# A change to a kernel

A Trainium2 kernel in raw Bass. Each change is traced through the code before it is run; then its result is given, and at the end why.

## The inputs

From the reference program:

~~~python
D_MODEL = 1024
BATCH = 1
SEQ = 512
DEPTH = 1
DEC_BATCH = 8
DEC_SEQ = 1
PAST_LEN = 1024
PAGE_SIZE = 128
MIX_WIDTH = D_MODEL
H_M = 4
MIX_M = MIX_WIDTH // 2
DH_M = MIX_M // H_M
H_A = 4
MIX_A = MIX_WIDTH - MIX_M
DH_A = MIX_A // H_A
H_IDX = 4
D_IDX = 64
TOPK_MAX = 256
N_MEM = 256
H_C = 4
DH_C = D_MODEL // H_C
D_FF = ((8 * D_MODEL // 3 + 127) // 128) * 128
CONV_W = 3
CHUNK = 128
Q_BLOCK = 128
ROPE_THETA = 10000.0
EPS = 1e-6
N_IN = 4 * MIX_M + 2 * H_M + 3 * MIX_A + H_IDX * D_IDX + D_IDX + H_IDX
kernel_name = 'hymba_mlstm_dsa_memxattn_convffn_step'
~~~

The reference program's inputs, by name, type and shape:

~~~text
x_prompt: float32 [1, 512, 1024]
x_sample: float32 [8, 1, 1024]
mem_prompt: float32 [1, 256, 1024]
cache_k: float32 [1, 80, 128, 4, 128]
cache_v: float32 [1, 80, 128, 4, 128]
cache_idx_k: float32 [1, 80, 128, 64]
cache_mem_k: float32 [1, 8, 256, 4, 256]
cache_mem_v: float32 [1, 8, 256, 4, 256]
state_mlstm_c: float32 [1, 8, 4, 128, 128]
state_mlstm_n: float32 [1, 8, 4, 128]
state_mlstm_m: float32 [1, 8, 4]
state_conv: float32 [1, 8, 2, 5632]
page_table: int32 [8, 8]
norm_mix: float32 [1, 1024]
w_in: float32 [1, 1024, 3916]
b_if: float32 [1, 8]
mlstm_norm: float32 [1, 512]
q_norm: float32 [1, 128]
k_norm: float32 [1, 128]
w_out: float32 [1, 1024, 1024]
norm_cross: float32 [1, 1024]
norm_mem: float32 [1, 1024]
w_cq: float32 [1, 1024, 1024]
w_ck: float32 [1, 1024, 1024]
w_cv: float32 [1, 1024, 1024]
w_co: float32 [1, 1024, 1024]
cq_norm: float32 [1, 256]
ck_norm: float32 [1, 256]
norm_ffn: float32 [1, 1024]
w_up: float32 [1, 1024, 5632]
conv_w: float32 [1, 3, 5632]
conv_b: float32 [1, 5632]
w_down: float32 [1, 2816, 1024]
~~~

## The kernel

This version passes the check below. Parts that the changes do not touch are left out, as marked.

~~~python
import numpy as np
from contextlib import ExitStack
import concourse.bass as bass
from concourse import mybir
F32 = mybir.dt.float32
F32R = mybir.dt.float32r
I32 = mybir.dt.int32
U32 = mybir.dt.uint32
ALU = mybir.AluOpType
ACT = mybir.ActivationFunctionType
AX = mybir.AxisListType.X
P = 128
D = 1024
KT = D // P
SEQ = 512
NTT = SEQ // P
B = 8
T = SEQ + B
HALF = T // 2
H = 4
DH = 128
MIX = H * DH
D_IDX = 64
N_MISC = H * D_IDX + D_IDX + H + 2 * H
# ... lines 25 to 27 left out
NPG = 8
PAST = NPG * PAGE
TOPK_P = 128
TOPK_S = 256
# ... lines 32 to 53 left out
def build(nc, A, O, last_stage=99):
    with ExitStack() as ctx:
# ... lines 56 to 71 left out
        ident = sb("ident", [P, P])
        ones = sb("ones", [P, P])
# ... lines 74 to 77 left out
        own = sb("own", [B, H, B])
# ... lines 79 to 92 left out
        ptw = sb("ptw", [B * NPG, 1], I32)
        pidx = sb("pidx", [B * NPG, 4], U32)
        ptr = sb("ptr", [B, NPG], I32)
        G_MIX, G_CROSS, G_MEM, G_FFN, G_CQ, G_ML, G_CB = 0, 8, 16, 24, 32, 34, 38
        R0 = cursor[0]
        def reg(name, shape, at, dt=F32):
            return nc.alloc_sbuf_tensor_at(name, shape, dt, offset=R0 + 4 * at)
# ... lines 100 to 113 left out
        srow = reg("srow", [2 * B, SEQ + 8], 32624)
        svals = reg("svals", [2 * B, 2, TOPK_S], 33144)
        sidx = reg("sidx", [2 * B, TOPK_S], 33656, U32)
        rowf = reg("rowf", [B, TOPK_S], 33912)
        maskf = reg("maskf", [B, TOPK_S], 34168)
# ... lines 119 to 125 stand in the diff
        mss = reg("mss", [P, 2], 34752)
        row_ss = tiny[:, 112:117]
        mem_in = reg("mem_in", [P, 2, D], 30048)
        mk_t = reg("mk_t", [P, 2, D], 16576)
        mv_t = reg("mv_t", [P, 2, D], 18656)
# ... lines 131 to 140 stand in the diff
        dv_junk = reg("dv_junk", [P, D], 13456)
        xs_n = reg("xs_n", [P, KT, B], 14496)
        z_i = reg("z_i", [P, 3, T], 4160)
        m_tok = reg("m_tok", [P, NTT, N_MISC], 5720)
        ms_tok = reg("ms_tok", [B, N_MISC], 7048)
        m_rot = reg("m_rot", [P, NTT, 3 * P], 8320)
        ms_rot = reg("ms_rot", [B, 3 * P], 9856)
        m_tmp = reg("m_tmp", [P, 2, 5 * D_IDX], 10240)
# ... lines 149 to 163 left out
        bank_full = [sem(f"bank{b}_full") for b in range(4)]
        bank_read = [sem(f"bank{b}_read") for b in range(4)]
        BANKS = [TA, TB, XA, XB]
        filled, taken = [0] * 4, [0] * 4
        def pe_bank(pe, b):
            if filled[b]:
                pe.wait_ge(bank_read[b], filled[b])
            filled[b] += 1
            return BANKS[b]
        def rd_bank(eng, b):
            taken[b] += 1
            eng.wait_ge(bank_full[b], taken[b])
            return BANKS[b]
# ... lines 177 to 181 left out
        def S(ins, s=None):
            signal(nc.scalar, ins, a_step if s is None else s)
        def V(ins, s=None):
            signal(nc.vector, ins, v_step if s is None else s)
# ... lines 186 to 189 left out
        def pe_product(s, out, m, kt, hi, lo, first=True, last=True, k0=0, ks=None):
            for k in ks or range(kt):
                for j, (w, x) in enumerate(((whi, hi), (whi, lo), (wlo, hi))):
# ... lines 193 to 198 left out
        def pe_sumsq(pe, stage, k, squares, width):
            pe.wait_ge(sq_ready, KT * stage + k + 1)
            w = width // 2
            for half in range(2):
                bank = pe_bank(pe, half) if k == 0 else BANKS[half]
                ins = nc.tensor.matmul(bank[:, 0:w], ones[:], squares[:, k % 2, half * w:(half + 1) * w],
# ... lines 205 to 213 left out
        def vec_norm(dve, stage, src, r, g0, h, width, lo=None):
            hi, lo = (ahi, alo) if lo is None else lo
            dve.wait_ge(rstd_ready, stage + 1)
            for k in range(KT + 1):
# ... lines 218 to 220 left out
                    nc.vector.scalar_tensor_tensor(h[:, k % 2, 0:width], src[:, k, 0:width], gains[:, g0 + k:g0 + k + 1],
                                                   r[:, 0:width], ALU.mult, ALU.mult).then_inc(hs_ready, 1)
                if k:
# ... lines 224 to 232 stand in the diff
        for g, first in (("aq", 12), ("ak", 16)):
            for h in range(H):
# ... lines 235 to 247 left out
        ROT = 5 * D_IDX
# ... lines 249 to 255 left out
            V(nc.vector.tensor_tensor(out[:, :, 0], t1[:, :, 0], t2[:, :, 0], ALU.subtract))
            return nc.vector.tensor_tensor(out[:, :, 1], t1[:, :, 1], t2[:, :, 1], ALU.add)
# ... lines 258 to 268 stand in the diff
        def pe_misc(pe):
            tile_ready(pe, "iq1")
            tile_ready(pe, "ikw")
            r = D_IDX + 3 * H
            for tt in range(NTT + 1):
                w = P if tt < NTT else B
                bank = pe_bank(pe, tt % 2)
                for f, rows in ((0, P), (1, P), (2, r)):
                    m = nc.tensor.transpose(bank[0:w, f * P:f * P + rows], z_i[0:rows, f, tt * P:tt * P + w],
                                            ident[0:rows, 0:rows])
                m.then_inc(bank_full[tt % 2], 1)
        def pe_idx_back(pe):
            pe.wait_ge(m_rot_ready, NTT + 1)
            for f in range(3):
                bank = pe_bank(pe, f % 2)
                for tt in range(NTT):
                    m = nc.tensor.transpose(bank[:, tt * P:(tt + 1) * P], m_rot[:, tt, f * P:(f + 1) * P], ident[:])
# ... lines 286 to 296 stand in the diff
            n = (qt + 1) * P
            for h in range(H):
                r = D_IDX * (h % 2)
                nc.tensor.matmul(pe_bank(pe, h % 2)[:, 0:n], iqT[r:r + D_IDX, h // 2, qt * P:(qt + 1) * P],
# ... lines 301 to 326 stand in the diff
        def pe_turn(pe, name):
            tile_ready(pe, name)
            n = TI[name]
            z = z_a[:, n - 3] if n < 15 else z_m[:, n - 15]
            if name[:2] != "mq":
                bank = pe_bank(pe, 0)
                for tt in range(NTT):
                    m = nc.tensor.transpose(bank[:, tt * P:(tt + 1) * P], z[:, tt * P:(tt + 1) * P], ident[:])
                m.then_inc(bank_full[0], 1)
            if name[:2] != "mv":
                i = 0 if name[:2] == "mk" else 1
                nc.tensor.transpose(pe_bank(pe, i)[0:B, 0:P], z[:, SEQ:T], ident[:]).then_inc(bank_full[i], 1)
        def pe_back(pe, g, h):
            j = H * g + h
            pe.wait_ge(rt_ready, j + 1)
            bank = pe_bank(pe, 0)
            for tt in range(NTT):
                m = nc.tensor.transpose(bank[:, tt * P:(tt + 1) * P], rt[:, j % 2, tt, :], ident[:])
            m.then_inc(bank_full[0], 1)
        def pe_back_s(pe, g):
            pe.wait_ge(rs_ready, g + 1)
            bank = pe_bank(pe, 1)
            src = sw if g == 0 else s_tok[:, 0, :]
            for h in range(H):
                m = nc.tensor.transpose(bank[:, h * B:(h + 1) * B], src[:, h * DH:(h + 1) * DH], ident[0:B, 0:B])
            m.then_inc(bank_full[1], 1)
        def act_misc(act):
            for tt in range(NTT + 1):
                bank = rd_bank(act, tt % 2)
                dst, w = (m_tok[:, tt, :], P) if tt < NTT else (ms_tok[:], B)
                S(nc.scalar.copy(dst, bank[0:w, 0:N_MISC]), bank_read[tt % 2])
            act.sem_inc(misc_tok, 1)
        def act_gates(act):
            act.wait_ge(gate_abs, 1)
            S(nc.scalar.activation(tiny[:, 0:20], tiny[:, 0:20], ACT.Exp))
            S(nc.scalar.activation(tiny[:, 0:20], tiny[:, 0:20], ACT.Ln, bias=ones[:, 0:1]), gate_ln)
        def act_idx_back(act):
            for f in range(3):
# ... lines 365 to 372 stand in the diff
        def act_idx_score(act, qt):
            n = (qt + 1) * P
            for h in range(H):
                j = 4 * (qt - 1) + h
                bank = rd_bank(act, h % 2)
                if j >= 2:
                    act.wait_ge(rl_used, j - 1)
# ... lines 380 to 399 stand in the diff
            act.wait_ge(sem_in, k)
            S(nc.scalar.activation(x, x, ACT.Ln, bias=epsc[0:x.shape[0]], scale=1.0 / n))
            S(nc.scalar.activation(x, x, ACT.Exp, scale=-0.5), sem_out)
        def act_turn(act, name):
            g, h = name[:2], int(name[2])
            if g in ("aq", "ak"):
                j = h + (H if g == "ak" else 0)
                if j:
                    act.wait_ge(rt_ready, j)
                if j == H:
                    act.wait_ge(rs_ready, 1)
            dst = {"aq": rw[:, 0], "ak": rw[:, 0], "av": av_tok[:, :, h * DH:(h + 1) * DH],
                   "mk": mk_tok[:, :, h * DH:(h + 1) * DH], "mv": mv_tok[:, :, h * DH:(h + 1) * DH]}.get(g)
            if dst is not None:
                bank = rd_bank(act, 0)
                if g in ("aq", "ak"):
                    S(nc.scalar.activation(rw[:, 1], bank[:].rearrange("p (t d) -> p t d", t=NTT), ACT.Square), head_sq)
# ... lines 417 to 422 left out
            if g in ("aq", "ak"):
                act.sem_inc(heads_turned, 1)
# ... lines 425 to 427 left out
        def act_norm_head(act, j):
            k = jn(j // H, j % H) + 1
            act_rms_small(act, tiny[:, 20:24], DH, head_ss, k, head_rstd)
        def act_back(act, g, h):
# ... lines 432 to 434 left out
            act.sem_inc(back_ready, 1)
# ... lines 436 to 443 left out
        def vec_misc(dve):
            v = nc.vector
            dve.wait_ge(misc_tok, 1)
            dve.wait_ge(consts_in, 16 * 18)
            for tt in range(NTT + 1):
                prompt = tt < NTT
                x, rot, w = (m_tok[:, tt], m_rot[:, tt], P) if prompt else (ms_tok[:], ms_rot[:], B)
                tab = rope_i[:, tt] if prompt else rope_is[:]
                cos, sin = (tab[:, a].unsqueeze(1).to_broadcast([w, 5, D_IDX // 2]) for a in range(2))
                V(rope(halves(x[:, 0:ROT], 5), halves(m_tmp[0:w, 0], 5), halves(m_tmp[0:w, 1], 5),
                       halves(rot[:, 0:ROT], 5), cos, sin))
                V(v.tensor_copy(rot[:, ROT:ROT + D_IDX], rot[:, H * D_IDX:ROT]), m_rot_ready)
                if prompt:
                    V(v.tensor_copy(iw_tok[:, tt], x[:, ROT:ROT + H]))
                V(v.tensor_tensor(gt[0:w, tt], x[:, ROT + H:N_MISC], bif[0:w], ALU.add))
# ... lines 459 to 466 stand in the diff
            V(nc.vector.scalar_tensor_tensor(f, f, 0.0, tiny[:, 0:20].rearrange("p (t h) -> p t h", h=H), ALU.min,
                                             ALU.subtract))
        def vec_new_score(dve):
            v = nc.vector
            t = rw[0:B, 2].rearrange("b t d -> b (t d)")[:, 0:256]
            V(v.tensor_tensor(t.rearrange("b (h d) -> b h d", h=H), ms_rot[:, 0:256].rearrange("b (h d) -> b h d", h=H),
                              ms_rot[:, 256:320].unsqueeze(1).to_broadcast([B, H, D_IDX]), ALU.mult))
            V(v.tensor_reduce(tiny[0:B, 96:100], t.rearrange("b (h d) -> b h d", h=H), AX, ALU.add))
            V(v.scalar_tensor_tensor(tiny[0:B, 100:104], tiny[0:B, 96:100], 0.0, ms_tok[:, ROT:ROT + H], ALU.max, ALU.mult))
            V(v.tensor_reduce(tiny[0:B, 41:42], tiny[0:B, 100:104], AX, ALU.add))
# ... lines 477 to 480 left out
        def vec_idx_score(dve, qt):
# ... lines 482 to 484 left out
            for h in range(H):
                dve.wait_ge(rl_ready, 4 * (qt - 1) + h + 1)
                w = iw_tok[:, qt, h:h + 1]
                if h == 0:
                    V(v.tensor_scalar(acc, tk[:, 2 + h % 2, 0:n], w, None, ALU.mult), rl_used)
                else:
                    V(v.scalar_tensor_tensor(acc, tk[:, 2 + h % 2, 0:n], w, acc, ALU.mult, ALU.add), rl_used)
            V(v.tensor_tensor(acc[:, qt * P:n], acc[:, qt * P:n], negm[:], ALU.add))
        def vec_idx_sel(dve, qt):
            v = nc.vector
            n = (qt + 1) * P
            acc = tk[:, qt % 2, 0:n]
            take_rounds(acc, tiny[:, 24:32], TOPK_P // 8)
# ... lines 498 to 512 stand in the diff
            row = srow[:, 0:SEQ + 1]
            if rounds_done[0] == 0:
                dve.wait_ge(srow_ready, 1)
                V(v.memset(srow[0:B, SEQ:SEQ + 1], TAKEN))
            for r in range(rounds_done[0], rounds_done[0] + n):
                m8 = svals[:, 0, r * 8:(r + 1) * 8]
                V(v.max(m8, row))
                V(v.max_index(sidx[:, r * 8:(r + 1) * 8], m8, row))
                V(v.match_replace(row, m8, row, TAKEN))
            rounds_done[0] += n
        def pe_sidx_merge(pe):
            pe.wait_ge(halves_ready, 1)
            nc.tensor.matmul(pe_bank(pe, 2)[0:B, 0:2 * TOPK_S], ident[0:2 * B, B:2 * B],
                             svals[:].rearrange("b a k -> b (a k)"), start=True, stop=True).then_inc(bank_full[2], 1)
        def vec_sidx_halves(dve):
            vec_rounds(dve, TOPK_S // 8 - rounds_done[0])
            V(nc.vector.tensor_copy(svals[:, 1], sidx[:]), halves_ready)
        def vec_sidx_merge(dve):
            v = nc.vector
            b = srow[0:B, 0:2 * TOPK_S]
            V(v.tensor_copy(b, rd_bank(dve, 2)[0:B, 0:2 * TOPK_S]), bank_read[2])
            dve.wait_ge(sv_stored, 16)
            V(v.tensor_tensor(maskf[:], svals[0:B, 0], srow[0:B, 0:TOPK_S][:, ::-1], ALU.is_ge))
            V(v.tensor_scalar(b[:, TOPK_S:], b[:, TOPK_S:], float(SEQ), None, ALU.add))
            V(v.tensor_tensor(rowf[:], svals[0:B, 1], srow[0:B, TOPK_S:2 * TOPK_S][:, ::-1], ALU.subtract))
            V(v.tensor_tensor(rowf[:], rowf[:], maskf[:], ALU.mult))
            V(v.tensor_tensor(rowf[:], rowf[:], srow[0:B, TOPK_S:2 * TOPK_S][:, ::-1], ALU.add))
            V(v.tensor_reduce(tiny[0:B, 40:41], rowf[:], AX, ALU.max))
            V(v.tensor_scalar(tiny[0:B, 40:41], tiny[0:B, 40:41], float(PAST), NEG, ALU.is_lt, ALU.mult))
            V(v.tensor_scalar(maskf[:], rowf[:], float(PAST), NEG, ALU.is_ge, ALU.mult))
            V(v.tensor_scalar(rowf[:], rowf[:], float(PAST - 1), None, ALU.min))
        def vec_sidx_lookup(dve, p0, p1):
# ... lines 545 to 558 left out
        def vec_norm_rope(dve, x, t1, t2, out, gain, tab, rstd_col, ready_s, j, w):
            v = nc.vector
            dve.wait_ge(head_rstd, j + 1)
            V(v.tensor_tensor(x, x, rstd_col.unsqueeze(2).to_broadcast([w, 4, DH]), ALU.mult))
            V(v.tensor_tensor(x, x, gain[0:w].unsqueeze(1).to_broadcast([w, 4, DH]), ALU.mult))
            spl = lambda y: y.rearrange("p t (a d) -> p t a d", a=2)
            V(rope(spl(x), spl(t1), spl(t2), spl(out), tab[0], tab[1]), ready_s)
        def vec_head_sum(dve, g, h):
            dve.wait_ge(heads_turned, H * g + h + 1)
            V(nc.vector.tensor_reduce(tiny[:, 20:24], rw[:, 1], AX, ALU.add), head_ss)
        def vec_head(dve, g, h):
# ... lines 570 to 575 left out
            vec_norm_rope(dve, rw[:, 0], rw[:, 1], rw[:, 2], rt[:, j % 2], (qg, kg)[g], tab, tiny[:, 20:24], rt_ready,
                          jn(g, h), P)
        def vec_head_s(dve, g):
            x = (sw[:] if g == 0 else s_tok[:, 0, :]).rearrange("b (h d) -> b h d", h=H)
            V(nc.vector.tensor_tensor(rw[0:B, 1], x, x, ALU.mult))
            V(nc.vector.tensor_reduce(tiny[0:B, 20:24], rw[0:B, 1], AX, ALU.add), head_ss)
            tab = [rope_ms[:, a].unsqueeze(1).to_broadcast([B, 4, DH // 2]) for a in range(2)]
            vec_norm_rope(dve, x, rw[0:B, 1], rw[0:B, 2], x, (qg, kg)[g], tab, tiny[0:B, 20:24], rs_ready, jn(g, H), B)
        def jn(g, h):
            return (H + 1) * g + h
        def pe_hooks(pe, n, q):
            for step in HOOKS.get((n, q), ()):
                what, _, arg = step.partition(":")
                if what == "misc":
                    pe_misc(pe)
                elif what == "idx_back":
                    pe_idx_back(pe)
                elif what == "idx_score":
# ... lines 594 to 599 stand in the diff
                    pe_att(pe, int(arg))
                elif what == "ml_prep":
                    pe_ml_prep(pe)
                elif what == "turn":
                    pe_turn(pe, arg)
                elif what == "back":
                    pe_back(pe, ("aq", "ak").index(arg[:2]), int(arg[2]))
                elif what == "back_s":
                    pe_back_s(pe, ("aq", "ak").index(arg))
        def act_hooks(act, n, q):
            for step in HOOKS.get((n, q), ()):
                what, _, arg = step.partition(":")
                if what == "misc":
                    act_misc(act)
                    act_gates(act)
                elif what == "idx_back":
                    act_idx_back(act)
                elif what == "idx_score":
# ... lines 618 to 623 stand in the diff
                    act_att(act, int(arg))
                elif what == "ml_prep":
                    act_ml_prep(act)
                elif what == "turn":
                    act_turn(act, arg)
                elif what == "norm":
                    act_norm_head(act, H * ("aq", "ak").index(arg[:2]) + int(arg[2]))
                elif what == "back":
                    act_back(act, ("aq", "ak").index(arg[:2]), int(arg[2]))
                elif what == "head_s":
                    act_rms_small(act, tiny[0:B, 20:24], DH, head_ss, jn(("aq", "ak").index(arg), H) + 1, head_rstd)
                elif what == "back_s":
                    act_back_s(act, ("aq", "ak").index(arg))
        def vec_hooks(dve, n, q):
            for step in HOOKS.get((n, q), ()):
                what, _, arg = step.partition(":")
                if what == "misc":
                    vec_misc(dve)
                    vec_gates(dve)
# ... lines 643 to 650 stand in the diff
                    vec_att(dve, int(arg))
                elif what == "ml_prep":
                    vec_ml_prep(dve)
                elif what == "idx_sel":
                    vec_idx_sel(dve, int(arg))
                elif what == "turn" and arg[:2] in ("aq", "ak"):
                    vec_head_sum(dve, ("aq", "ak").index(arg[:2]), int(arg[2]))
                elif what == "norm":
                    vec_head(dve, ("aq", "ak").index(arg[:2]), int(arg[2]))
                elif what == "head_s":
                    vec_head_s(dve, ("aq", "ak").index(arg))
        def pool_hooks(pool, n):
            c = {2: 0, 8: 1, 10: 2, 12: 3}.get(n)
            if c is not None:
# ... lines 665 to 671 stand in the diff
         ya_ready, dn_ready, rden_ready, qkn_ready, ab_ready, arow_ready, mrow_ready, mb_ready, em_ready, md_ready, dd_ready, wd_ready, nd_done,
         wv_ready, h_ready, hsq_ready, hrs_ready, sig_exp, ym_ready, n_ready, qm_ready, cs_in, sc_in,
         y_hi, y_lo, sst_ready, sx_a, sx_b, shs_ready) = (sem(x) for x in (
# ... lines 675 to 701 left out
        def sp_weights(sp, t):
            s = t % 2
            w = A[("w_ck", "w_cv", "w_out")[t // 8]][0].rearrange("(k p) c -> p k c", p=P)
# ... lines 705 to 711 stand in the diff
                act.wait_ge(x_in_s, 16 * (NTT + 2))
            S(nc.scalar.activation(PJ[1], mem_in[:, t].rearrange("p (a b) -> p a b", a=2), ACT.Square, accum_out=mss[:, t:t + 1]))
            if t == 1:
# ... lines 715 to 720 left out
        def pe_mem_in(pe):
# ... lines 722 to 724 left out
            for k in range(KT):
                for mt in range(2):
                    m = nc.tensor.transpose(mem_area(k)[:, mt * P:(mt + 1) * P], mem_in[:, mt, k * P:(k + 1) * P], ident[:])
# ... lines 728 to 769 left out
        def pe_att(pe, i):
            if 0 <= i - 1 < N_ATT:
# ... lines 772 to 776 left out
                m.then_inc(bank_full[0], 1)
            if i < N_ATT:
# ... lines 779 to 781 left out
                nc.tensor.matmul(pe_bank(pe, 2 + i % 2)[:, 0:(qt + 1) * P], z_a[:, h, qt * P:(qt + 1) * P],
                                 z_a[:, H + h, 0:(qt + 1) * P], start=True, stop=True).then_inc(bank_full[2 + i % 2], 1)
# ... lines 784 to 792 left out
        def act_att(act, i):
            if 0 <= i - 1 < N_ATT:
# ... lines 795 to 800 left out
                act.sem_inc(p_turned, 1)
# ... lines 802 to 832 left out
        sp = reg("sp_row", [HB, 2 * P + 1], 24544)[:]
        def pe_satt_rows(pe):
            pe.wait_ge(rows_found, 1)
# ... lines 836 to 840 left out
            m.then_inc(bank_full[2], 1)
# ... lines 842 to 848 left out
        def pool_satt(pool):
            def gather(cache, b):
# ... lines 851 to 880 left out
        def vec_satt_k(dve, b):
# ... lines 882 to 885 left out
            dve.sem_inc(k_used, 2)
        def vec_satt_sum(dve, b):
# ... lines 888 to 891 left out
            dve.sem_inc(sx_a, 1)
        def pe_satt_soft(pe):
# ... lines 894 to 898 left out
            nc.tensor.matmul(bank[0:HB, 2 * P:2 * P + 1], own[:].rearrange("r h b -> r (h b)"), tiny[0:B, 40:41],
                             start=False, stop=True).then_inc(bank_full[2], 1)
        def pe_satt_turn(pe):
# ... lines 902 to 905 left out
            nc.tensor.matmul(bank[:, 2 * HB:3 * HB], aw[0:HB, 1, 0:P], ident[0:HB, 0:HB], start=True,
                             stop=True).then_inc(bank_full[3], 1)
# ... lines 908 to 910 left out
        def vec_satt_soft(dve):
# ... lines 912 to 920 left out
            dve.sem_inc(spT_ready, 1)
# ... lines 922 to 937 left out
        def act_satt_v(act):
            act.wait_ge(v_used, B)
            S(nc.scalar.copy(S64[:, 0:HB], BANKS[1][:, 0:HB]), bank_read[1])
            act.sem_inc(satt_act, 1)
# ... lines 942 to 961 left out
        def pe_ml_prep(pe):
# ... lines 963 to 967 left out
            m.then_inc(bank_full[2], 1)
            pe.wait_ge(ab_ready, 1)
            for i in range(2):
# ... lines 971 to 973 left out
                m.then_inc(bank_full[0], 1)
        def act_ml_prep(act):
            for i in range(2):
                S(nc.scalar.copy(rows[:, i], rd_bank(act, 0)[0:H, :]), bank_read[0])
            act.sem_inc(arow_ready, 1)
# ... lines 979 to 987 left out
        def pe_ml_rows(pe, h):
            pe.wait_ge(mrow_ready, 1)
            for i, r in enumerate((2, 1)):
                nc.tensor.matmul(pe_bank(pe, i)[:], rowsel[0:H, h, :], rows[:, r], start=True,
                                 stop=True).then_inc(bank_full[i], 1)
# ... lines 993 to 1001 left out
        def pe_ml_score(pe, h, st):
            n = SEQ - st * P
            nc.tensor.matmul(pe_bank(pe, 2 + st % 2)[:, 0:n], z_m[:, H + h, st * P:(st + 1) * P],
                             z_m[:, h, st * P:SEQ], start=True, stop=True).then_inc(bank_full[2 + st % 2], 1)
# ... lines 1006 to 1015 left out
        def pe_ml(pe, h):
# ... lines 1017 to 1032 left out
            m.then_inc(bank_full[0], 1)
# ... lines 1034 to 1037 left out
            m.then_inc(bank_full[1], 1)
# ... lines 1039 to 1042 left out
            nc.tensor.matmul(pe_bank(pe, 0)[:], ones[:], hsq[:], start=True, stop=True).then_inc(bank_full[0], 1)
        def act_ml_m(act):
            S(nc.scalar.copy(mb[:], rd_bank(act, 0)[:]), bank_read[0])
            act.sem_inc(mb_ready, 1)
        def act_ml_em(act):
            S(nc.scalar.activation(em[:], rd_bank(act, 1)[:], ACT.Exp, scale=-1.0), bank_read[1])
            act.sem_inc(em_ready, 1)
        def act_ml(act, h):
# ... lines 1051 to 1057 left out
            for st in range(NTT):
# ... lines 1059 to 1065 left out
                act.sem_inc(dd_ready, 1)
# ... lines 1067 to 1093 left out
        def vec_ml(dve, h):
# ... lines 1095 to 1097 left out
            for st in range(NTT):
# ... lines 1099 to 1102 left out
                dve.sem_inc(wd_ready, 1)
# ... lines 1104 to 1150 left out
        def pe_mls(pe):
            pe.wait_ge(qm_ready, 1)
            nc.tensor.matmul(pe_bank(pe, 2)[:, 0:4 * HB], ones[0:B, :], qm[:].rearrange("r q h b -> r (q h b)"),
                             start=True, stop=True).then_inc(bank_full[2], 1)
            for b in range(B):
                for i in range(2):
                    nc.tensor.matmul(pe_bank(pe, 2 + i)[:], rowsel[:, b, :], s_tok[:, 1 + i, :], start=True,
                                     stop=True).then_inc(bank_full[2 + i], 1)
# ... lines 1159 to 1163 left out
            nc.tensor.matmul(pe_bank(pe, 0)[:, 0:HB], ones[:], sx[:, 1], start=True, stop=True).then_inc(bank_full[0], 1)
# ... lines 1165 to 1245 left out
        def vec_key_norm(dve):
# ... lines 1247 to 1251 left out
            dve.sem_inc(mk_ready, 1)
# ... lines 1253 to 1285 left out
        def act_mixers(act):
# ... lines 1287 to 1311 left out
            act.sem_inc(mix_stored, 1)
# ... lines 1313 to 1320 left out
        def vec_mixers(dve):
# ... lines 1322 to 1339 left out
            dve.sem_inc(ya_ready, 1)
# ... lines 1341 to 1401 left out
        def sp_stream(sp, stage, start=0):
# ... lines 1403 to 1525 left out
        def pe_turn_in(pe, k0, k1):
            pe.wait_ge(x_in_s, 16 * (NTT + 1) + 16 * 6)
            if k0 == 0:
# ... lines 1529 to 1531 left out
                m.then_inc(bank_full[2], 1)
            for k in range(k0, k1):
# ... lines 1534 to 1536 left out
                m.then_inc(bank_full[3 - k % 2], 1)
# ... lines 1538 to 1544 left out
        def vec_mem_keys(dve, f0, f1):
            v = nc.vector
            for f in range(f0, f1):
                V(v.tensor_scalar(mkT[:, f], rd_bank(dve, 2 + f % 2)[:, 0:NMEM], gains[:, G_CQ + f % 2:G_CQ + f % 2 + 1], SCALE_C,
                                  ALU.mult, ALU.mult), bank_read[2 + f % 2])
                dve.sem_inc(kn_ready, 1)
        def pe_mem_keys(pe, f0, f1):
            pe.wait_ge(mk_ready, 1)
            for f in range(f0, f1):
# ... lines 1554 to 1556 left out
                m.then_inc(bank_full[2 + f % 2], 1)
# ... lines 1558 to 1639 left out
        def pe_sumsq_prompt(pe, f):
            pe.wait_ge(sq_ready, 2 * KT + f + 1)
            nc.tensor.matmul(XA, ones[:], sq2[:, f % 2, 0:SEQ], start=(f == 0), stop=(f == KT - 1)).then_inc(sq_used, 1)
# ... lines 1643 to 1734 left out
        def act_query_rstd(act, h):
# ... lines 1736 to 1740 left out
            act.sem_inc(rq_ready, 1)
# ... lines 1742 to 1852 left out
        def vec_sample_rows(dve, i):
# ... lines 1854 to 1858 left out
            dve.sem_inc(ta_read, 1)
        def vec_key_rows(dve, table, n):
            for use in table.get(n, []):
# ... lines 1862 to 1867 left out
                nc.vector.tensor_tensor(k, k, bank.unsqueeze(1).to_broadcast([P, 2, SEQ]), ALU.mult).then_inc(ta_read, 1)
# ... lines 1869 to 1980 left out
        def pool_key(pool, m):
# ... lines 1982 to 1985 left out
            nc.gpsimd.tensor_tensor(k[:], k[:], qb[:, m % 2].unsqueeze(1).to_broadcast([P, 2, D]), ALU.mult).then_inc(kq_ready, 1)
# ... lines 1987 to 2002 left out
        def vec_sample_soft(dve):
            v = nc.vector
            V(v.tensor_copy(xp[:], ta_got(dve, "soft")[0:HB, 0:NMEM]))
            dve.sem_inc(ta_read, 1)
            V(v.tensor_reduce(xc[0:HB, 8:9], xp[:], AX, ALU.max))
            V(v.tensor_scalar(xc[0:HB, 9:10], xc[0:HB, 8:9], -SCALE_C, None, ALU.mult))
            dve.sem_inc(so_dve, 1)
# ... lines 2010 to 2013 left out
            dve.sem_inc(so_dve, 1)
        def vec_sample_turn(dve):
# ... lines 2016 to 2019 left out
            dve.sem_inc(ta_read, 1)
            dve.sem_inc(so_dve, 1)
        def act_sample_soft(act):
            act.wait_ge(so_dve, SO_MAX)
            S(nc.scalar.activation(xp[:], xp[:], ACT.Exp, bias=xc[0:HB, 9:10], scale=SCALE_C, accum_out=xc[0:HB, 10:11]))
            act.sem_inc(so_act, 1)
# ... lines 2026 to 2036 left out
        def act_sample_v(act):
            act.wait_ge(xs_used, B)
            S(nc.scalar.copy(xO[:], TB))
            act.sem_inc(so_act, 1)
# ... lines 2041 to 2045 left out
        def vec_sample_out(dve):
# ... lines 2047 to 2054 left out
            dve.sem_inc(so_dve, 1)
# ... lines 2056 to 2073 left out
        def act_sample_co(act):
# ... lines 2075 to 2078 left out
            act.sem_inc(so_act, 1)
# ... lines 2080 to 2097 left out
        def pe_hist(pe):
            pe.wait_ge(hist_in, 16)
            pe.wait_ge(rstd_ready, 3)
            for i in range(2):
# ... lines 2102 to 2105 left out
                m.then_inc(bank_full[2 + i], 1)
        def taps(j):
            return cw[:, j].unsqueeze(2).to_broadcast([P, 2 * NFT, B])
        def vec_hist(dve):
# ... lines 2110 to 2120 left out
            dve.sem_inc(so_dve, 1)
# ... lines 2122 to 2158 left out
        def vec_up(dve):
# ... lines 2160 to 2171 left out
            def sample_conv(i0, i1):
# ... lines 2173 to 2177 left out
                dve.sem_inc(so_dve, 1)
# ... lines 2179 to 2198 left out
        def pe_last(pe):
            for i in range(2 * NFT // 4):
# ... lines 2201 to 2203 left out
                m.then_inc(bank_full[i % 2], 1)
# ... lines 2205 to 2241 left out
        def pe_out(pe):
            for o in range(2):
                pe.wait_ge(out_free[o], BASE["down"][o] + KT // 2)
            for k in range(KT):
# ... lines 2246 to 2248 left out
                m.then_inc(bank_full[k % 2], 1)
            for i in range(2):
# ... lines 2251 to 2253 left out
                m.then_inc(bank_full[2 + i], 1)
# ... lines 2255 to 2265 left out
        def vec_out(dve):
            for i in range(2):
                V(nc.vector.tensor_copy(ys_tok[:, i * SEQ:(i + 1) * SEQ], rd_bank(dve, 2 + i)[0:B, :]), bank_read[2 + i])
            dve.sem_inc(so_dve, 1)
# ... lines 2270 to 2334 left out
        def _(sp):
# ... lines 2336 to 2339 left out
            for n, (name, col) in enumerate(IN_TILES):
# ... lines 2341 to 2343 left out
                if name == "ikw":
                    w = C_IQ + H * D_IDX
                    sp.dma_start(raw[:, s, :, 0:D_IDX + H], w_in[:, :, w:w + D_IDX + H]).then_inc(consts_in, 16)
                    sp.dma_start(raw[:, s, :, D_IDX + H:D_IDX + 3 * H], w_in[:, :, C_G:C_G + 2 * H]).then_inc(consts_in, 16)
                    sp.wait_ge(consts_in, 16 * 20)
                    sp.sem_inc(raw_full[s], 16)
# ... lines 2350 to 2384 left out
        def _(act):
# ... lines 2386 to 2437 left out
            for n, (name, _) in enumerate(IN_TILES):
# ... lines 2439 to 2443 left out
                if n == 2:
                    dst, rows = z_i[0:D_IDX + 3 * H, 2], D_IDX + 3 * H
# ... lines 2446 to 2451 left out
        def _(dve):
# ... lines 2453 to 2456 left out
            dve.sem_inc(sq_ready, KT)
            dve.wait_ge(consts_in, 16 * 18)
            ptf = tiny[0:B * NPG, 104:109]
# ... lines 2460 to 2467 left out
            V(v.tensor_tensor(xs_n[:], rd_bank(dve, 3)[:, 0:KT * B].rearrange("p (k b) -> p k b", k=KT),
                              gains[:, G_MIX:G_MIX + KT].unsqueeze(2).to_broadcast([P, KT, B]), ALU.mult), bank_read[3])
            dve.sem_inc(hs_ready, KT - 2)
            dve.wait_ge(xT_ready, 4)
            V(v.tensor_tensor(alo[:, :, SEQ:T], xs_n[:], ahi[:, :, SEQ:T].bitcast(F32), ALU.subtract))
            for k in range(KT):
# ... lines 2474 to 2479 stand in the diff
            vec_tail(dve)
        @block.tensor
        def _(pe):
# ... lines 2483 to 2485 left out
            t.transpose(pe_bank(pe, 0)[:, 0:82], vecs[:], ident[0:82, 0:82])
            bank = TA
            for j in range(3):
                m = t.transpose(bank[:, 128 + j * 44:128 + (j + 1) * 44], cwrows[:, j, :], ident[0:44, 0:44])
            m.then_inc(bank_full[0], 1)
            pe.wait_ge(xT_ready, 3)
            bank = pe_bank(pe, 3)
            for k in range(KT):
                m = t.transpose(bank[:, k * B:(k + 1) * B], xs_in[:, k * P:(k + 1) * P], ident[0:B, 0:B])
            m.then_inc(bank_full[3], 1)
            pe.wait_ge(hs_ready, 2)
            for k in range(KT):
                if k >= NTT:
                    pe.wait_ge(nlo_ready, k - NTT + 1)
                for tt in range(NTT):
                    m = t.transpose(in_area(k)[:, tt * P:(tt + 1) * P], x_in[:, tt, k * P:(k + 1) * P], ident[:])
# ... lines 2502 to 2506 left out
            pe.sem_inc(sq_used, KT)
# ... lines 2508 to 2546 left out
~~~

## The check

Each version is built for the chip and then run in the instruction-level simulator with its race detector on. The run must end, and the outputs must be finite and agree with the reference within bounds. A version can fail by a data race, a semaphore race, a deadlock, NaN or inf, wrong values, a read of memory that it has not written, or a refusal by the build. The simulator fills memory that was never written with NaN and refuses most reads of bytes that still belong to an earlier tile.

## Change 1, to the kernel above

~~~diff
--- before.py
+++ after.py
@@ -119,7 +119,12 @@
         sv = reg("sv", [B, MIX], 33912)
         rowT = reg("rowT", [P, 2, B], 34424, U32)
         maskT = reg("maskT", [P, 2, B], 34440)
-        iqS = reg("iqS", [D_IDX, H, B], 34456)
+        iqS = reg("iqS", [P, B, 32], 7368)
+        selB = reg("selB", [B, 2, 2, 2 * B], 7624)
+        m4 = reg("m4", [B, H], 7688)
+        lw = reg("lw", [B, 2, 4, 32], 7696)
+        wsel = reg("wsel", [P, 2, 2, 2, 2 * B], 7952)
+        rl_s = reg("rl_s", [P, 2, 4, P], 4160)
         iwb = reg("iwb", [P, B, H], 34488)
         tiny = reg("tiny", [P, 200], 34520)
         ya_s = reg("ya_s", [P, H, B], 34720)
@@ -131,10 +136,8 @@
         kvT = reg("kvT", [P, 2, NMEM], 23904)
         hmhi = nc.alloc_sbuf_tensor_at("hmhi", [P, KT, NMEM], F32R, offset=ahi_at)
         hmlo = nc.alloc_sbuf_tensor_at("hmlo", [P, KT, NMEM], F32R, offset=ahi_at + 4 * KT * T)
-        s_scr = reg("s_scr", [P, 4, 2, B, H], 7400)
-        s_sum = reg("s_sum", [P, 4, 2, B], 7656)
         sg = reg("sg", [B * NPG, 2048], 30048)
-        ikc = reg("ikc", [D_IDX, B * NPG, 32], 23904)
+        ikc = reg("ikc", [P, 16, B * NPG], 23904)
         x_in = reg("x_in", [P, NTT, D], 4160)
         xs_in = reg("xs_in", [B, D], 8320)
         sq_junk = reg("sq_junk", [P, D], 12416)
@@ -224,9 +227,9 @@
                     dve.wait_ge(nhi_ready, KT * stage + k)
                     nc.vector.tensor_tensor(lo[:, k - 1, 0:width], h[:, (k - 1) % 2, 0:width],
                                             hi[:, k - 1, 0:width].bitcast(F32), ALU.subtract).then_inc(nlo_ready, 1)
-        HOOKS = {(3, 1): ["misc"], (5, 2): ["idx_back"], (5, 3): ["idx_score:1"], (6, 0): ["gather:0"], (6, 3): ["idx_score:2"],
-                 (7, 1): ["idx_sel:1"], (8, 2): ["idx_score:3"], (8, 3): ["idx_sel:2"], (9, 0): ["gather:1"], (9, 1): ["idx_sel:3"],
-                 (11, 0): ["gather:2"], (13, 0): ["gather:3"], (14, 0): ["sidx"], (26, 0): ["ml_prep"],
+        HOOKS = {(3, 1): ["misc"], (5, 2): ["idx_back"], (5, 3): ["idx_score:1"], (6, 0): ["gather:0"], (6, 1): ["gscore:0"], (6, 3): ["idx_score:2"],
+                 (7, 1): ["idx_sel:1"], (8, 2): ["idx_score:3"], (8, 3): ["idx_sel:2"], (9, 0): ["gather:1"], (9, 1): ["gscore:1", "idx_sel:3"],
+                 (11, 0): ["gather:2"], (11, 1): ["gscore:2"], (13, 0): ["gather:3"], (13, 1): ["gscore:3"], (14, 0): ["sidx"], (26, 0): ["ml_prep"],
                  (19, 1): ["turn:mq0"], (20, 2): ["turn:mq1"], (21, 1): ["turn:mq2"], (21, 2): ["turn:mq3"]}
         def at(n, q, step):
             HOOKS.setdefault((n, q), []).append(step)
@@ -258,11 +261,11 @@
         def tile_ready(eng, name):
             s, u = uses(TI[name])
             eng.wait_ge(out_free[s], u + 1)
-        (misc_tok, gate_abs, gate_ln, iqT_ready, m_rot_ready, iwm_ready, rl_used, rl_ready, sg_full, ikc_full, s_scr_ready,
-         s_sum_ready, srow_ready, halves_ready, rows_found, rt_ready, rs_ready, head_sq, head_ss, head_rstd,
+        (misc_tok, gate_abs, gate_ln, iqT_ready, m_rot_ready, iwm_ready, rl_used, rl_ready, sg_full, ikc_full, rls_ready,
+         selB_ready, srow_ready, halves_ready, rows_found, rt_ready, rs_ready, head_sq, head_ss, head_rstd,
          back_ready, sv_stored, stores, pidx_ready) = (sem(x) for x in (
-             "misc_tok gate_abs gate_ln iqT_ready m_rot_ready iwm_ready rl_used rl_ready sg_full ikc_full s_scr_ready "
-             "s_sum_ready srow_ready halves_ready rows_found rt_ready rs_ready head_sq head_ss head_rstd "
+             "misc_tok gate_abs gate_ln iqT_ready m_rot_ready iwm_ready rl_used rl_ready sg_full ikc_full rls_ready "
+             "selB_ready srow_ready halves_ready rows_found rt_ready rs_ready head_sq head_ss head_rstd "
              "back_ready sv_stored stores pidx_ready").split())
         rt_stored = [sem("rt_stored0"), sem("rt_stored1")]
         heads_turned = sem("heads_turned")
@@ -286,11 +289,16 @@
                 m.then_inc(bank_full[f % 2], 1)
             bank = pe_bank(pe, 1)
             for h in range(H):
-                m = nc.tensor.transpose(bank[0:D_IDX, h * B:(h + 1) * B], ms_rot[:, h * D_IDX:(h + 1) * D_IDX],
+                m = nc.tensor.transpose(bank[:, h * B:(h + 1) * B],
+                                        ms_rot[:, h * D_IDX:(h + 1) * D_IDX].unsqueeze(1).to_broadcast([B, 2, D_IDX]),
                                         ident[0:B, 0:B])
             m.then_inc(bank_full[1], 1)
+            pe.wait_ge(selB_ready, 1)
             pe.wait_ge(iwm_ready, 1)
-            m = nc.tensor.matmul(pe_bank(pe, 0)[:, 0:B * H], ones[0:B, :], tiny[0:B, 64:96], start=True, stop=True)
+            bank = pe_bank(pe, 0)
+            for r in range(2):
+                m = nc.tensor.matmul(bank[:, r * 64:(r + 1) * 64], lw[:, r].rearrange("b g x -> b (g x)"),
+                                     selB[:].rearrange("b g s c -> b (g s c)"), start=True, stop=True)
             m.then_inc(bank_full[0], 1)
         def pe_idx_score(pe, qt):
             pe.wait_ge(iqT_ready, 3)
@@ -301,26 +309,28 @@
                                  iqT[r:r + D_IDX, 2, 0:n], start=True, stop=True).then_inc(bank_full[h % 2], 1)
         def pe_gather(pe, c):
             pe.wait_ge(sg_full, 16 * (c + 1))
-            for g in range(4):
-                bank = pe_bank(pe, g % 2)
+            for g in range(2):
+                bank = pe_bank(pe, g)
                 for r in range(8):
-                    m = nc.tensor.transpose(bank[0:D_IDX, r * D_IDX:(r + 1) * D_IDX],
-                                            sg[:, (g * 8 + r) * D_IDX:(g * 8 + r + 1) * D_IDX], ident[0:B * NPG, 0:B * NPG])
-                m.then_inc(bank_full[g % 2], 1)
-            pe.wait_ge(ikc_full, 4 * (c + 1))
+                    m = nc.tensor.transpose(bank[:, r * B * NPG:(r + 1) * B * NPG], sg[:, (g * 8 + r) * P:(g * 8 + r + 1) * P],
+                                            ident[0:B * NPG, 0:B * NPG])
+                m.then_inc(bank_full[g], 1)
+        def pe_gather_score(pe, c):
+            pe.wait_ge(ikc_full, 2 * (c + 1))
+            bank = pe_bank(pe, 2)
+            for b in range(B):
+                r, g = 32 * (b % 4), b // 4
+                m = nc.tensor.matmul(bank[r:r + 32, g * P:(g + 1) * P], iqS[:, b, :], ikc[:, :, b * NPG:(b + 1) * NPG],
+                                     start=True, stop=True)
+            m.then_inc(bank_full[2], 1)
+        def pe_sidx(pe):
+            pe.wait_ge(rls_ready, 4)
             bank = pe_bank(pe, 0)
-            for b in range(B):
-                for pg in range(2):
-                    j = (pg * B + b) * H
-                    p0 = b * NPG + 4 * pg
-                    m = nc.tensor.matmul(bank[:, j:j + H], ikc[:, p0:p0 + 4, :].rearrange("d a r -> d (a r)"),
-                                         iqS[:, :, b], start=True, stop=True)
-            m.then_inc(bank_full[0], 1)
-        def pe_sidx(pe):
-            pe.wait_ge(s_sum_ready, 1)
-            bank = pe_bank(pe, 0)
-            for c in range(4):
-                m = nc.tensor.transpose(bank[0:2 * B, c * P:(c + 1) * P], s_sum[:, c].rearrange("p g b -> p (g b)"), ident[:])
+            for r in range(2):
+                for n, (g, s) in enumerate(((0, 0), (0, 1), (1, 0), (1, 1))):
+                    keys = rl_s[:, s].rearrange("p c (x q) -> p (c x) q", q=NPG)[:, :, 4 * g:4 * g + 4]
+                    m = nc.tensor.matmul(bank[0:2 * B, r * 256:(r + 1) * 256], wsel[:, r, g, s], keys,
+                                         start=(n == 0), stop=(n == 3))
             m.then_inc(bank_full[0], 1)
             nc.tensor.matmul(pe_bank(pe, 1)[0:2 * B, 0:1], own[:, 0:2, :].rearrange("r h b -> r (h b)"), tiny[0:B, 41:42],
                              start=True, stop=True).then_inc(bank_full[1], 1)
@@ -365,8 +375,12 @@
                 bank = rd_bank(act, f % 2)
                 S(nc.scalar.copy(iqT[:, f, :], bank[:]), bank_read[f % 2])
                 act.sem_inc(iqT_ready, 1)
-            S(nc.scalar.copy(iqS[:].rearrange("d h b -> d (h b)"), rd_bank(act, 1)[0:D_IDX, 0:H * B]), bank_read[1])
-            S(nc.scalar.copy(iwb[:].rearrange("p b h -> p (b h)"), rd_bank(act, 0)[:, 0:H * B]), bank_read[0])
+            act.wait_ge(selB_ready, 1)
+            q = rd_bank(act, 1)[:, 0:H * B].rearrange("p (h b) -> p b h", h=H)
+            for r in range(2):
+                p = slice(r * D_IDX, (r + 1) * D_IDX)
+                S(nc.scalar.copy(iqS[p, :, r * H:(r + 1) * H], q[p]), bank_read[1] if r else None)
+            S(nc.scalar.copy(wsel[:].rearrange("p r g s c -> p (r g s c)"), rd_bank(act, 0)[:, 0:P]), bank_read[0])
             act.dma_start(O["p_idx_k"][0, 0].rearrange("(t p) d -> p t d", p=P),
                           m_rot[:, :, H * D_IDX:ROT]).then_inc(stores, 16)
             act.dma_start(O["s_idx_k"][0, :, 0, :], ms_rot[:, H * D_IDX:ROT]).then_inc(stores, 16)
@@ -380,20 +394,20 @@
                 S(nc.scalar.activation(tk[:, 2 + h % 2, 0:n], bank[:, 0:n], ACT.Relu), bank_read[h % 2])
                 act.sem_inc(rl_ready, 1)
         def act_gather(act, c):
-            for g in range(4):
-                bank = rd_bank(act, g % 2)
-                S(nc.scalar.copy(ikc[:, :, g * 8:(g + 1) * 8].rearrange("d q r -> d r q"),
-                                 bank[0:D_IDX, :].rearrange("d (r q) -> d r q", r=8)), bank_read[g % 2])
+            for g in range(2):
+                bank = rd_bank(act, g)
+                S(nc.scalar.copy(ikc[:, g * 8:(g + 1) * 8, :], bank[:].rearrange("p (r q) -> p r q", r=8)), bank_read[g])
                 act.sem_inc(ikc_full, 1)
-            S(nc.scalar.activation(s_scr[:, c].rearrange("p g b h -> p (g b h)"), rd_bank(act, 0)[:, 0:2 * B * H],
-                                   ACT.Relu), bank_read[0])
-            act.sem_inc(s_scr_ready, 1)
+        def act_gather_score(act, c):
+            S(nc.scalar.activation(rl_s[:, :, c, :], rd_bank(act, 2)[:, 0:2 * P].rearrange("p (s k) -> p s k", s=2), ACT.Relu),
+              bank_read[2])
+            act.sem_inc(rls_ready, 1)
         def act_sidx(act):
             bank = rd_bank(act, 0)
-            for c in range(4):
-                S(nc.scalar.copy(srow[:, 0:SEQ].rearrange("b (g c r) -> b g c r", g=4, c=4)[:, :, c],
-                                 bank[0:2 * B, c * P:(c + 1) * P].rearrange("b (g r) -> b g r", g=4)),
-                  bank_read[0] if c == 3 else None)
+            for r in range(2):
+                S(nc.scalar.copy(srow[:, 0:SEQ].rearrange("b (q x r) -> b r x q", q=4, r=2)[:, r],
+                                 bank[0:2 * B, r * 256:(r + 1) * 256].rearrange("b (x q) -> b x q", q=4)),
+                  bank_read[0] if r else None)
             S(nc.scalar.copy(srow[:, SEQ:SEQ + 1], rd_bank(act, 1)[0:2 * B, 0:1]), bank_read[1])
             act.sem_inc(srow_ready, 1)
         def act_rms_small(act, x, n, sem_in, k, sem_out):
@@ -459,8 +473,19 @@
             f = gt[:, :, H:2 * H]
             ab = tiny[:, 0:20].rearrange("p (t h) -> p t h", h=H)
             V(v.scalar_tensor_tensor(ab, f, -1.0, f, ALU.mult, ALU.min), gate_abs)
-            V(v.tensor_tensor(tiny[0:B, 64:96].rearrange("r (b h) -> r b h", b=B), own[:].rearrange("r h b -> r b h"),
-                              ms_tok[:, ROT:ROT + H].unsqueeze(1).to_broadcast([B, B, H]), ALU.mult), iwm_ready)
+            for r in range(2):
+                V(v.tensor_tensor(lw[:, r, :, r * H:(r + 1) * H], m4[:].unsqueeze(2).to_broadcast([B, 4, H]),
+                                  ms_tok[:, ROT:ROT + H].unsqueeze(1).to_broadcast([B, 4, H]), ALU.mult),
+                  iwm_ready if r else None)
+        def vec_sample_sel(dve):
+            v = nc.vector
+            for t in (iqS, lw, selB):
+                V(v.memset(t[:], 0.0))
+            V(v.tensor_tensor(m4[:], own[:, 0, 0:4], own[:, 0, 4:8], ALU.add))
+            for g in range(2):
+                for s in range(2):
+                    V(v.tensor_copy(selB[:, g, s, g * B + 4 * s:g * B + 4 * s + 4], own[:, 0, 4 * s:4 * s + 4]),
+                      selB_ready if g and s else None)
         def vec_gates(dve):
             f = gt[:, :, H:2 * H]
             dve.wait_ge(gate_ln, 1)
@@ -498,15 +523,6 @@
             o = (0, 2, 5)[qt - 1]
             V(v.tensor_scalar(selb[:, o:o + qt + 1, :].rearrange("p a b -> p (a b)"), acc, 0.1 * TAKEN, NEG,
                               ALU.is_gt, ALU.mult))
-        def vec_gather(dve, c):
-            if c < 3:
-                return
-            v = nc.vector
-            dve.wait_ge(s_scr_ready, 4)
-            x = s_scr[:].rearrange("p c g b h -> p (c g) (b h)")
-            V(v.tensor_tensor(x, x, iwb[:].rearrange("p b h -> p (b h)").unsqueeze(1).to_broadcast([P, 8, B * H]), ALU.mult))
-            V(v.tensor_reduce(s_sum[:].rearrange("p c g b -> p (c g b)"),
-                              s_scr[:].rearrange("p c g b h -> p (c g b) h"), AX, ALU.add), s_sum_ready)
         rounds_done = [0]
         def vec_rounds(dve, n):
             v = nc.vector
@@ -594,6 +610,8 @@
                     pe_idx_score(pe, int(arg))
                 elif what == "gather":
                     pe_gather(pe, int(arg))
+                elif what == "gscore":
+                    pe_gather_score(pe, int(arg))
                 elif what == "sidx":
                     pe_sidx(pe)
                 elif what == "att":
@@ -618,6 +636,8 @@
                     act_idx_score(act, int(arg))
                 elif what == "gather":
                     act_gather(act, int(arg))
+                elif what == "gscore":
+                    act_gather_score(act, int(arg))
                 elif what == "sidx":
                     act_sidx(act)
                 elif what == "att":
@@ -643,8 +663,6 @@
                     vec_new_score(dve)
                 elif what == "idx_score":
                     vec_idx_score(dve, int(arg))
-                elif what == "gather":
-                    vec_gather(dve, int(arg))
                 elif what == "rounds":
                     vec_rounds(dve, int(arg))
                 elif what == "att":
@@ -665,7 +683,7 @@
                 if c == 0:
                     pool.wait_ge(pidx_ready, 1)
                 else:
-                    pool.wait_ge(ikc_full, 4 * c)
+                    pool.wait_ge(ikc_full, 2 * c)
                 nc.gpsimd.indirect_dma_start(sg[:], None, A["cache_idx_k"][0].rearrange("n (c r) d -> (n c) (r d)", c=4),
                                              bass.IndirectOffsetOnAxis(ap=pidx[:, c:c + 1], axis=0)).then_inc(sg_full, 16)
         (att_max, att_exp, att_p, p_turned, pv_done, k_row, k_used, rowT_ready, sp_max, satt_act, sp_ready, spT_ready, v_used,
@@ -705,7 +723,7 @@
             sp.wait_ge(split_full[s], mem_base(t))
             sp.dma_start(raw[:, s], w[:, :, t % 8 * P:(t % 8 + 1) * P]).then_inc(raw_full[s], 16)
         def sp_mem(sp):
-            sp.wait_ge(ikc_full, 16)
+            sp.wait_ge(ikc_full, 8)
             sp.dma_start(mem_in[:], A["mem_prompt"][0].rearrange("(t p) d -> p t d", p=P)).then_inc(x_in_s, 16)
         def act_mem_square(act, t):
             if t == 0:
@@ -2474,6 +2492,7 @@
                 dve.wait_ge(nhi_ready, k + 1)
                 v.scalar_tensor_tensor(alo[:, k, 0:SEQ], in_area(k), gains[:, G_MIX + k:G_MIX + k + 1],
                                        ahi[:, k, 0:SEQ].bitcast(F32), ALU.mult, ALU.subtract).then_inc(nlo_ready, 1)
+            vec_sample_sel(dve)
             for n in range(N_IN):
                 for q in range(4):
                     vec_hooks(dve, n, q)
~~~

### Trace

1. Hunks in order.
 - Regions: `iqS` becomes `[P, B, 32]` at 7368. New are `selB` 7624, `m4` 7688, `lw` 7696, `wsel` 7952 and `rl_s` 4160. `s_scr` and `s_sum` go, and `ikc` becomes `[P, 16, 64]`.
 - `HOOKS`: `gscore:0..3` added after the gathers.
 - Semaphores: `rls_ready` and `selB_ready` replace `s_scr_ready` and `s_sum_ready`.
 - PE: `pe_idx_back` (banks 0, 1), `pe_gather`, the new `pe_gather_score` (bank 2), `pe_sidx`.
 - ACT: `act_idx_back`, `act_gather`, `act_gather_score`, `act_sidx`.
 - DVE: `vec_misc` writes `lw`; new `vec_sample_sel`; `vec_gather` removed.
 - Dispatchers; thresholds `2 * c` in pool and 8 in `sp_mem`; the call of `vec_sample_sel` before the DVE hook loop.

2. Region arithmetic, in words per partition.
 - `N_MISC = 256 + 64 + 4 + 8 = 332`.
 - `m_tok` at 5720 takes 4·332 = 1328 and ends at 7048.
 - `ms_tok` at 7048 ends at 7380, on partitions 0–7.
 - `iqS` takes 8·32 = 256, so it spans 7368–7624. `selB` takes 64, to 7688; `m4` to 7692; `lw` 7696–7952; `wsel` 128, to 8080; `m_rot` starts at 8320.
 - The new areas do not overlap one another, but `iqS` starts 12 words before `ms_tok` ends. The old tenant, `s_scr`, began at 7400.
 - The shared words are `ms_tok` columns 320..331 and `iqS[0:8, 0, 0:12]`. Columns 320..323 are the index weights `ms_tok[:, ROT:ROT + H]`, and 324..331 are the gate columns.
 Are both live together?

3. Accesses to those words, in time.
 - DVE: `for t in (iqS, lw, selB): V(v.memset(t[:], 0.0))`, before its hook loop.
 - ACT at (3,1): `S(nc.scalar.copy(dst, bank[0:w, 0:N_MISC]), ...)` with tt = 4 writes `ms_tok`.
 - DVE in `vec_misc`: reads columns 324..331 into `gt`, then reads 320..323 for `lw`. `vec_new_score` reads 320..323 again.
 - ACT at (5,2): `S(nc.scalar.copy(iqS[p, :, r * H:(r + 1) * H], q[p]), ...)`. With r = 0 it writes `iqS[0:64, 0, 0:4]`, the very bytes of columns 320..323 on partitions 0–7.
 - PE reads `iqS[:, 0, :]` from (6,1).

4. Is the memset ordered before the ACT write of `ms_tok`? The last DVE signals before the memset are the `nlo_ready` increments of the `alo` loop; the memset follows them. The next new signal, `selB_ready`, is awaited only in `pe_idx_back` and `act_idx_back`. `act_misc` waits only through `rd_bank(act, tt % 2)`, which is filled by PE transposes of `z_i`. `pe_misc` itself waits on the tiles and the banks. The DVE loop holds nothing but `vec_hooks(dve, n, q)` before `vec_tail`, so DVE gives the input tiles no later product that could carry the order. On the printed lines, nothing orders the two writes.

5. Is the ACT write of `iqS` at (5,2) ordered after the DVE reads of columns 320..323? The copy needs `selB_ready` (signalled earlier than `misc`) and `bank_full[1]`. PE raises that one after `pe.wait_ge(m_rot_ready, NTT + 1)`, and only afterwards waits for `iwm_ready`. `m_rot_ready` reaches 5 inside the `vec_misc` loop, before the `lw` products. `act_gates` waited for `gate_abs`, which is also signalled before those products. The order `lw` read → `iwm_ready` → `bank_full[0]` therefore reaches ACT only at the `wsel` copy, after both `iqS` copies. `vec_new_score` lies later still and signals nothing printed that ACT awaits here. A second unordered pair, write against read.

6. What would follow if timing were kind? `act_misc` overwrites the zeros after the memset. `iqS[0:8, 0, 4:8]` should stay zero, since r = 1 fills only partitions 64–127. It would hold gate values instead, so the odd-row scores of sample 0 gain a term from partitions 0–7. `wsel` at r = 1 weights x = 4..7, so the error enters the ranking. Columns 8..11 meet zero weights. On a chip, wrong scores are a second consequence.

7. `x_in` spans 4160–8256 and also covers the memset areas. The memset comes after `dve.wait_ge(nhi_ready, k + 1)` for k = 7 and a read of `in_area(7)`, so the transposes that read `x_in` have landed. That closes.

8. `rl_s` 4160–5184 lies in `z_i` 4160–5720. `act_misc` consumed the banks filled from `z_i` at (3,1) before ACT writes `rl_s` at (6,1), in the same queue after a `bank_full` wait. That closes as far as printed; regions left out cannot be checked.

9. Gather counts. Chunk c raises `ikc_full` by 2, giving 2, 4, 6, 8. Pool waits 2·c and `sp_mem` 8, so both follow the last evacuation of `sg`. `ikc` is rewritten at (9,0) after `act_gather_score` 0 waited for bank 2, which PE filled after reading `ikc`. `rls_ready` reaches 4 before `pe_sidx`. These close.

10. Operands. Outputs at partitions 0, 32, 64 and 96 are the column tiles that the Trainium skill's TensorE page allows. `keys` is [128, 64, 4] = 256 columns, and two results fill the 512 columns of one bank. The second `start` clears bits only after the first group ended, and the PSUM page says data stay. Key row c·32 + 2x + r matches the `"b (q x r)"` layout of `srow`.

11. Weights. `lw` row block b%4 at x = r·4 + h, times `selB` at column g·8 + 4s + j, gives weight only to sample 4s + j. The mapping agrees with the placement `r, g = 32 * (b % 4), b // 4`. Unused rows are zero through the memsets. No fault here. The bank 2 counters depend in part on unseen lines.

12. Weighing. The deadlock and count questions closed. The 12-word overlap of `iqS` with `ms_tok` gives unordered write–write (memset against `ms_tok` copy) and read–write (`lw` and `vec_new_score` against the `iqS` copy) pairs, independent of data. The detector should meet these first. The forecast is a data race.

Verdict before the run: it fails with a data race (chance of passing: 5 in 100).

### Result

The version was refused by the build.

~~~text
AssertionError: matmul: the stationary operand (lhsT) lowers to [[384, 8], [0, 2], [1, 64]], which must be a [K, M] pattern with exactly one free dimension (got 3 dims including the partition dim); slice or rearrange lhsT so its free dims merge (the compiler back end: "RHS AP can only have one free dimension")
  line 2500, in build: @block.tensor
  line 2543, in _: pe_hooks(pe, n, q)
  line 608, in pe_hooks: pe_idx_back(pe)
  line 292, in pe_idx_back: m = nc.tensor.transpose(bank[:, h * B:(h + 1) * B],
~~~

## Trying a fix

The message prints the stationary operand as [[384, 8], [0, 2], [1, 64]]: 8 rows of `ms_rot` at pitch 384, a repeat of 2 with step 0, and 64 columns. Change 1 set this off in `pe_idx_back` with `unsqueeze(1).to_broadcast([B, 2, D_IDX])`; steps 0 and 1 cannot merge into one free dimension. The other printed stationary operands are contiguous. With `act_idx_back` left as it is, the repair must still fill both 64-partition halves of bank 1. Two plain transposes per head, at output partitions 0 and 64, do so without another SBUF copy. Steps 2 to 5 also hold: `iqS` at 7368 overlaps `ms_tok` up to 7380. Moving `iqS` to 7400 cures that. `selB` and `m4` can use `wsel`'s words, because their last reads precede the `bank_full[0]` signal that the `wsel` copy awaits.

~~~diff
--- before.py
+++ after.py
@@ -120,7 +120,7 @@
         rowT = reg("rowT", [P, 2, B], 34424, U32)
         maskT = reg("maskT", [P, 2, B], 34440)
-        iqS = reg("iqS", [P, B, 32], 7368)
-        selB = reg("selB", [B, 2, 2, 2 * B], 7624)
-        m4 = reg("m4", [B, H], 7688)
+        iqS = reg("iqS", [P, B, 32], 7400)
+        selB = reg("selB", [B, 2, 2, 2 * B], 7952)
+        m4 = reg("m4", [B, H], 8016)
         lw = reg("lw", [B, 2, 4, 32], 7696)
         wsel = reg("wsel", [P, 2, 2, 2, 2 * B], 7952)
@@ -290,7 +290,7 @@
             bank = pe_bank(pe, 1)
             for h in range(H):
-                m = nc.tensor.transpose(bank[:, h * B:(h + 1) * B],
-                                        ms_rot[:, h * D_IDX:(h + 1) * D_IDX].unsqueeze(1).to_broadcast([B, 2, D_IDX]),
-                                        ident[0:B, 0:B])
+                for r in range(2):
+                    m = nc.tensor.transpose(bank[r * D_IDX:(r + 1) * D_IDX, h * B:(h + 1) * B],
+                                            ms_rot[:, h * D_IDX:(h + 1) * D_IDX], ident[0:B, 0:B])
             m.then_inc(bank_full[1], 1)
             pe.wait_ge(selB_ready, 1)
~~~

Each stationary operand is now [8, 64] with one free dimension, and both halves land in bank 1 before its signal. `iqS` spans 7400 to 7656, clear of `ms_tok` and `lw`. `selB` and `m4` end at 8016 and 8020 inside `wsel`, whose writer waits for both reads through `bank_full[0]`. The total space does not grow. The remaining risk is a hidden tenant of `rl_s` or `wsel`, or the bank 2 counters, which rest on left-out lines. Chance of passing: 66 in 100.

The patched version was refused by the build.

~~~text
DOES NOT COMPILE: (Matmult: I-5884)Source Kernel "kernel:"File "kernel.py",line 293 [INTERNAL_ERROR] [NCC_IBIR151] PSUM partition on transpose matrix multiplication outputs must be 0, got partition 64 instead!
[cut]
~~~

### A second try, on top of the first

The first fault is gone: the stationary operand is accepted. The first patch fell short, because its second transpose per head starts its output at partition 64. The message, which is cut, names a transpose at line 293, gives that partition as 64 and requires 0. It sets that rule for transpose outputs. With r = 1, `bank[r * D_IDX:(r + 1) * D_IDX, ...]` is partitions 64 to 127. A repair must still place the samples' queries there, since `act_idx_back` copies `q[p]` on the same partitions. An ordinary matmul with `ident[0:B, 0:B]` as the moving operand gives the same product, and `pe_satt_turn` already moves values through such an identity product. `pe_gather_score` likewise gives matmul outputs starts of 32, 64 and 96. No other printed transpose output starts above partition 0.

~~~diff
--- before.py
+++ after.py
@@ -291,6 +291,6 @@
             for h in range(H):
                 for r in range(2):
-                    m = nc.tensor.transpose(bank[r * D_IDX:(r + 1) * D_IDX, h * B:(h + 1) * B],
-                                            ms_rot[:, h * D_IDX:(h + 1) * D_IDX], ident[0:B, 0:B])
+                    m = nc.tensor.matmul(bank[r * D_IDX:(r + 1) * D_IDX, h * B:(h + 1) * B],
+                                         ms_rot[:, h * D_IDX:(h + 1) * D_IDX], ident[0:B, 0:B], start=True, stop=True)
             m.then_inc(bank_full[1], 1)
             pe.wait_ge(selB_ready, 1)
~~~

The eight products are ordinary [8, 64] by [8, 8] matmuls, so the rule for transposes no longer applies, and partition 64 is a legal column tile. Each `start` clears bits only, and no product accumulates, so earlier columns keep their data. Bank counts and signals stay as they were. The remaining risk is what the refusals hid: the bank 2 order between readers and hidden tenants of the moved regions, neither fully visible in the printed lines. Chance of passing: 70 in 100.

The patched version passed the check.

The run confirms that the patched version passes the check; it was not run on a chip. The patch cures the fault for the check. Both halves of `iqS` still receive the queries, now through eight matmuls with the identity in place of four transposes. The lower half could have stayed a transpose, since its output starts at partition 0. The moves of `iqS`, `selB` and `m4` were never tested alone, so the run does not prove that they were needed.

## Why change 1 failed

The build decides the case: the input of a transpose is its stationary operand, and that operand may have only one free dimension. Before the change, `pe_idx_back` passed the plain slice `ms_rot[:, h * D_IDX:(h + 1) * D_IDX]`, which has one.

The first try met a second rule of the build: a float32 transpose on PE, as here, must start its output at the first partition. The old output, `bank[0:D_IDX, ...]`, did so. The ordinary float32 matmuls that replace the transposes here are not held to this.

On a chip. The build refuses this version, so no program exists and nothing reaches a chip.

The trace in hindsight. Step 10 fell short: under "Operands" it tested the score outputs and `keys`, but never the input of the rewritten transpose. Step 1 listed `pe_idx_back` only by its banks. It was thus assumed that a broadcast view may serve as the transpose's input. Writing the view out as step and count pairs would have shown the zero step.

The overlap of steps 2 to 5 recounts correctly: `ms_tok` ends at 7048 + 332 = 7380 and `iqS` began at 7368. The patched version does not have it, since `iqS` starts at 7400. No run reached the race. It could not come first, because the build ends before any simulation; step 12 therefore ranked it wrongly.

To carry over. When a change feeds a broadcast or rearranged view to a matmul or transpose, write out the step and count pairs of the stationary operand and check that its free dimensions merge into one, before looking for races. For a float32 transpose on PE, check also that its output starts at partition 0.
